# Two-layer feed-forward and attention, convolution, S5 mixer network

A Trainium2 kernel in Tile, and a series of changes to it. Each change is traced through the code, then its result is given.

Each of two layers runs `ffn1`, `mixer` and `ffn2` on a residual `self.x` held in SBUF, with features on the 128 partitions and 256 time columns along the free axis. Weights arrive in chunks, most of them split into high and low parts; TensorE accumulates products in PSUM banks, and VectorE and ScalarE evacuate and transform them. `norm_block` gathers squares of the residual in `self.acc`, and `norm_end` turns them into the row factor `rb` that later multiplies the products. All instructions from `self.nc` go into `Recorder`, whose `add` derives predecessors from overlapping regions (`hist`) and from slot rings (`first`, `users`). `schedule` orders the operations by priced list scheduling, and `flush` emits them in that order, with the framework supplying the semaphores.

## The inputs

The reference program's inputs, by name, type and shape:

~~~text
x: float32 [1, 256, 1024]
ffn1_norm: float32 [2, 1024]
ffn1_w_up: float32 [2, 1024, 5632]
ffn1_w_down: float32 [2, 2816, 1024]
mix_norm: float32 [2, 1024]
w_in: float32 [2, 1024, 5376]
b_gate: float32 [2, 3072]
s5_lambda_re: float32 [2, 16, 64]
s5_lambda_im: float32 [2, 16, 64]
s5_log_dt: float32 [2, 16]
s5_b_re: float32 [2, 16, 64, 16]
s5_b_im: float32 [2, 16, 64, 16]
s5_c_re: float32 [2, 16, 16, 64]
s5_c_im: float32 [2, 16, 16, 64]
s5_d: float32 [2, 256]
s5_w_glu: float32 [2, 256, 512]
w_br_s5: float32 [2, 256, 1024]
attn_q_gain: float32 [2, 64]
attn_k_gain: float32 [2, 64]
attn_rel_bias: float32 [2, 8, 257]
w_br_attn: float32 [2, 512, 1024]
conv_w_dw: float32 [2, 31, 256]
conv_b_dw: float32 [2, 256]
conv_ln_g: float32 [2, 256]
conv_ln_b: float32 [2, 256]
w_br_conv: float32 [2, 256, 1024]
w_out: float32 [2, 1024, 1024]
ffn2_norm: float32 [2, 1024]
ffn2_w_up: float32 [2, 1024, 5632]
ffn2_w_down: float32 [2, 2816, 1024]
~~~

## The kernel

This version passes the check below. Parts that the changes do not touch are left out, as marked.

~~~python
from contextlib import ExitStack
import numpy as np
import concourse.bass as bass
import concourse.tile as tile
from concourse import mybir
from concourse._compat import with_exitstack
from concourse.masks import make_identity
F32 = mybir.dt.float32
F32R = mybir.dt.float32r
I32 = mybir.dt.int32
AF = mybir.ActivationFunctionType
ALU = mybir.AluOpType
AX = mybir.AxisListType
PSUM = bass.MemoryType.PSUM
L, P, T, DM, DFF = 2, 128, 256, 1024, 2816
KD, KF = DM // P, DFF // P
EPS = 1e-6
NH, HD = 8, 64
CW = 31
U0, Q0, K0, V0, Z0, G0 = 0, 2, 6, 10, 14, 18
CHT = 8
MAGIC = 12582912.0
TWO_PI = 6.283185307179586
# ... lines 24 to 28 left out
LOG2E = float(1.0 / np.log(2.0))
def _cols(name, nk, cols):
    return [(name, k, c) for c in cols for k in range(nk)]
GLU = 4
def plan():
    out = []
    for l in range(L):
        for f in ("ffn1", "ffn2"):
            o = []
            if not out:
                o += [(f + "_w_up", k, c) for k in range(KD) for c in (0, KF, 1, KF + 1)]
            for i in range(2 if not out else 0, KF):
                o += _cols(f + "_w_up", KD, (i, KF + i))
            o += _cols(f + "_w_down", KF - 1, (0, 1)) + [(f + "_w_down", KF - 1, c) for c in (0, 1)]
            o += _cols(f + "_w_down", KF, range(2, KD))
            if f == "ffn1":
                o += _cols("w_in", KD, (U0, U0 + 1, Z0, Z0 + 2, Z0 + 1, Z0 + 3))
                for c0 in (Q0, K0, V0):
                    o += [("w_in", k, c0 + c) for k in range(KD) for c in range(4)]
                o += _cols("w_in", KD, range(G0, G0 + 24))
                o += _cols("w_br_attn", 4, range(KD))
                o += _cols("w_br_conv", 2, range(GLU))
                o += _cols("s5_w_glu", 2, (0, 2, 1, 3))
                o += _cols("w_br_conv", 2, range(GLU, KD))
                o += _cols("w_br_s5", 2, range(KD))
                o += _cols("w_out", KD, range(KD))
            out += [(l,) + t for t in o]
    return out
NATIVE = ("w_br_conv", "s5_w_glu", "w_br_s5")
PLAN = plan()
INDEX = {t: i for i, t in enumerate(PLAN)}
NCH = -(-len(PLAN) // CHT)
PCOLS = {}
_n = 0
for _name, _w in (("g1", 8), ("gm", 8), ("g2", 8), ("bg", 24), ("dw", 62), ("db", 2), ("lg", 2), ("lb", 2),
                  ("sd", 2), ("lre", 8), ("lim", 8), ("ldt", 8), ("qg", 1), ("kg", 1),
                  ("ct", 512)):
    PCOLS[_name] = (_n, _n + _w)
    _n += _w
NPC, NSM = _n, PCOLS["ct"][0]
TMP = dict(ev=4, th=3, sq=2, sa=2, sc=2, mc=4, s=2, pt=2, cv=2, jk=2)
BANKS = dict(mm=3, at=2, y=1, pq=1, ax=1)
class Op:
    __slots__ = ("eng", "cost", "lat", "rank", "call", "succ", "npred", "preds", "ready", "start", "seq")
def _aps(vals):
    return [v for v in vals if isinstance(v, bass.AP)]
class Engine:
    def __init__(self, rec, real, eng):
        self._r, self._real, self._e = rec, real, eng
    def __getattr__(self, name):
        fn = getattr(self._real, name)
        def call(*args, **kw):
            self._r.add(self._e, name, fn, args, kw)
        return call
class Recorder:
    def __init__(self, nc):
        self.ops, self.hist, self.rank = [], {}, 0
        self.open = None
        self.rings, self.users, self.first = {}, {}, {}
        self.tensor = Engine(self, nc.tensor, "pe")
        self.vector = Engine(self, nc.vector, "dve")
        self.scalar = Engine(self, nc.scalar, "act")
        self.sync = Engine(self, nc.sync, "sp")
        self.gpsimd = Engine(self, nc.gpsimd, "pool")
    def tile(self, pool, tag, bufs, shape, dt, name):
        t = pool.tile(shape, dt, name=name, tag=tag, bufs=bufs)
        key = t.tensor.name
        ring = self.rings.setdefault((id(pool), tag), [])
        ring.append(key)
        if len(ring) > bufs:
            self.first[key] = ring[-1 - bufs]
        return t
    @staticmethod
    def region(ap):
        if not hasattr(ap.tensor, "tag"):
            return None
        dims = [tuple(d) for d in ap.ap]
        step = max(dims[0][0], 1)
        p0, f0 = divmod(ap.offset, step)
        if ap.space == PSUM:
            return ap.tensor.name, 0, P, 0, 1 << 30
        return ap.tensor.name, p0, p0 + dims[0][1], f0, f0 + sum(a * (n - 1) for a, n in dims[1:]) + 1
    def together(self):
        self.open = Op()
        self.open.call = None
    def apart(self):
        self.open = None
    def add(self, eng, name, fn, args, kw):
        more = self.open is not None and self.open.call is not None
        if self.open is not None:
            assert eng == "pe"
            op = self.open
        else:
            op = Op()
        if more:
            op.call.append((fn, args, kw))
        else:
            op.eng, op.call, op.rank, op.seq = eng, [(fn, args, kw)], self.rank, len(self.ops)
            if eng == "pe" and op.rank > 0:
                op.rank = -1
            op.succ, op.npred, op.cost, op.preds = [], 0, 0.0, {}
        outs = _aps([kw.get("out", args[0] if args else None), kw.get("accum_out")])
        ins = _aps(list(args[0 if "out" in kw else 1:]) + [v for k, v in kw.items() if k not in ("out", "accum_out")])
        cost, op.lat = self.price(eng, name, outs, ins, kw)
        op.cost += cost
        preds = {}
        for aps, write in ((ins, False), (outs, True)):
            for ap in aps:
                r = self.region(ap)
                if r is None:
                    continue
                if write and r[0] in self.first:
                    for o in self.users.get(self.first[r[0]], ()):
                        preds[o.seq] = o
                h = self.hist.setdefault(r[0], [])
                keep = []
                for e in h:
                    q, o, w = e
                    hit = o is not op and q[1] < r[2] and r[1] < q[2] and q[3] < r[4] and r[3] < q[4]
                    if hit and (write or w):
                        preds[o.seq] = o
                    if not (hit and write and q[1] >= r[1] and q[2] <= r[2] and q[3] >= r[3] and q[4] <= r[4]):
                        keep.append(e)
                keep.append((r, op, write))
                self.hist[r[0]] = keep
                self.users.setdefault(r[0], []).append(op)
        for q, o in preds.items():
            if q not in op.preds and o is not op:
                op.preds[q] = o
                o.succ.append(op)
                op.npred += 1
        if not more:
            self.ops.append(op)
    @staticmethod
    def price(eng, name, outs, ins, kw):
        n = 1
        for d in list(outs[0].ap)[1:]:
            n *= d[1]
        if name == "dma_start":
            return (max(0.5, 1.43e-3 * n), 2.0) if eng == "sp" else (1.0, 2.0 + 2.5e-3 * n)
        if eng == "pe":
            if name == "transpose":
                return 0.1, 0.2
            if n == 1:
                return 0.224, 0.2
            if kw["rhs"].dtype != F32R or n < 256:
                rows = outs[0].partition_size()
                return max(n / 2370.0 * 4 * rows / P, 0.03), 0.2
            return n / 2240.0 + 0.006, 0.2
        scal = 0.06 if any(a.free_size() == 1 for a in ins) and n > 1 else 0
        psum = any(a.space == PSUM for a in outs + ins)
        if eng == "act":
            return 0.12 + n / 1200.0 + scal + (0.1 if kw.get("accum_out") is not None else 0), 0.2
        if name == "reciprocal":
            return 0.06 + 8 * n / 960.0, 0.16
        if name == "tensor_reduce":
            n = 1
            for d in list(ins[0].ap)[1:]:
                n *= d[1]
        fast = name in ("tensor_scalar", "tensor_copy") and not psum
        rate = 1920.0 if fast else 480.0 if name == "tensor_tensor_scan" else 960.0
        return 0.068 + scal + n / rate + (0.06 if kw.get("accum_out") is not None else 0), 0.16
    def schedule(self):
        import heapq
        engs = ("pe", "dve", "act", "sp", "pool")
        free = dict.fromkeys(engs, 0.0)
        wait = {e: [] for e in engs}
        can = {e: [] for e in engs}
        for op in self.ops:
            op.ready = 0.0
            if op.npred == 0:
                heapq.heappush(wait[op.eng], (0.0, op.seq, op))
        order = []
        left = len(self.ops)
        while left:
            best = None
            for e in engs:
                t = free[e]
                if not can[e]:
                    if not wait[e]:
                        continue
                    t = max(t, wait[e][0][0])
                if best is None or t < best[0]:
                    best = (t, e)
            t, e = best
            soon = [r for r, _, op in wait[e][:4] if t < r < t + 0.2 and op.rank == -2]
            if soon:
                free[e] = min(soon)
                continue
            while wait[e] and wait[e][0][0] <= t:
                _, q, op = heapq.heappop(wait[e])
                heapq.heappush(can[e], (op.rank, q, op))
# ... lines 221 to 225 left out
            for s in op.succ:
# ... lines 227 to 231 left out
                if s.npred == 0:
                    heapq.heappush(wait[s.eng], (s.ready, s.seq, s))
        self.length = max(free.values())
        return order
    def flush(self, tc):
        with tc.manual_schedule():
            for op in self.schedule():
                for fn, args, kw in op.call:
                    fn(*args, **kw)
X_LOADS = {(0, 0): (0, 1), (0, 512): (1, 2), (1, 0): (2, 4), (2, 0): (4, 8)}
MARGIN, AUX_MARGIN = 0.3, 0.8
WARM = 5
RAW = 3
RANKS = (1, 2, 3)
class Builder:
    def __init__(self, ctx, tc, x_d, w_d, p_d, s_d, b_d, out_d):
        self.tc, self.real, self.nc = tc, tc.nc, Recorder(tc.nc)
        self.x_d, self.w_d, self.p_d, self.s_d, self.b_d, self.out_d = x_d, w_d, p_d, s_d, b_d, out_d
        pool = lambda name, bufs=1, **kw: ctx.enter_context(tc.tile_pool(name=name, bufs=bufs, **kw))
        self.const = pool("const")
        self.res = pool("res")
        self.chunk = pool("chunk")
        self.big = pool("big")
        self.tp = pool("tp")
        self.sm = pool("sm", 2)
        self.ps = pool("ps", space=PSUM)
        self.chunks = {}
        self.fetched = 0
        self.uid = 0
    def nm(self, s):
        self.uid += 1
        return f"{s}_{self.uid}"
    def tile(self, pool, shape, dt, tag, bufs=1):
        return self.nc.tile(pool, tag, bufs, shape, dt, self.nm(tag))
    def tmp(self, tag, w=T):
        return self.tile(self.tp, [P, w], F32, tag, TMP[tag])
    def small(self, w, s="s", dt=F32):
        return self.tile(self.sm, [P, w], dt, f"{s}{w}", 1 if w in (8, 24) else 2)
    def bank(self, tag="mm"):
        return self.tile(self.ps, [P, 512], F32, tag, BANKS[tag])
    def rank(self, r):
        self.nc.rank = r
    def fetch(self, upto):
        nc = self.nc
        while self.fetched <= min(upto, NCH - 1):
            c = self.fetched
            n = min(CHT, len(PLAN) - c * CHT) * P
            if PLAN[c * CHT][1] in NATIVE:
                raw = self.tile(self.chunk, [P, CHT * P], F32, "lo", 4)
# ... lines 281 to 284 left out
            raw = self.tile(self.chunk, [P, CHT * P], F32, "raw", RAW)
            hi = self.tile(self.chunk, [P, CHT * P], F32R, "hi", 4)
            lo = self.tile(self.chunk, [P, CHT * P], F32R, "lo", 4)
# ... lines 288 to 297 left out
    def wt(self, key, n=1):
        i = INDEX[key]
        c, o = divmod(i, CHT)
        self.fetch(c + 2)
        hi, lo = self.chunks[c]
        s = slice(o * P, (o + n) * P)
        return hi[:, s], None if lo is None else lo[:, s]
    def prod(self, out, keys, ops, ks, start, stop):
        nc = self.nc
        for n, k in enumerate(ks):
            wh, wl = self.wt(keys(k))
            if wl is None:
                nc.tensor.matmul(out, lhsT=wh, rhs=ops[:, k, :], start=start and n == 0,
                                 stop=stop and n == len(ks) - 1)
                continue
            if not isinstance(ops, tuple):
                last = stop and n == len(ks) - 1
                both = lambda: nc.tensor.matmul(out, lhsT=wh, rhs=ops[:, k, :, :].rearrange("p r t -> p (r t)"),
                                                start=start and n == 0, stop=last)
                if not last:
                    both()
                nc.tensor.matmul(out[:, :T], lhsT=wl, rhs=ops[:, k, 0, :], start=False, stop=False)
                if last:
                    both()
                continue
            xh, xl = ops[0][:, k, :], ops[1][:, k, :]
            nc.tensor.matmul(out, lhsT=wh, rhs=xh, start=start and n == 0, stop=False)
            nc.tensor.matmul(out, lhsT=wh, rhs=xl, start=False, stop=False)
            nc.tensor.matmul(out, lhsT=wl, rhs=xh, start=False, stop=stop and n == len(ks) - 1)
    def block(self, out, l, name, c, ops, nk, lo=0, hi=None):
        hi = nk if hi is None else hi
        self.prod(out, lambda k: (l, name, k, c), ops, range(lo, hi), lo == 0, hi == nk)
    def quad(self, outs, l, name, cs, ops, nk):
        for k in range(nk):
            for o, c in zip(outs, cs):
                self.block(o, l, name, c, ops, nk, k, k + 1)
    def pair(self, outs, l, name, cs, ops, nk):
        for o, c in zip(outs, cs):
            self.block(o, l, name, c, ops, nk, 0, nk - 1)
        for o, c in zip(outs, cs):
            self.block(o, l, name, c, ops, nk, nk - 1, nk)
    def rsqrt(self, v, w):
        nc = self.nc
        y = self.small(w, "y")
        t = self.small(w, "nt")
        nc.vector.tensor_scalar(out=y.bitcast(I32), in0=v.bitcast(I32), scalar1=-0.5, scalar2=float(0x5F3759DF),
                                op0=ALU.mult, op1=ALU.add)
        for _ in range(3):
            nc.vector.tensor_tensor(out=t, in0=y, in1=y, op=ALU.mult)
            nc.vector.scalar_tensor_tensor(out=t, in0=t, scalar=-0.5, in1=v, op0=ALU.mult, op1=ALU.mult)
            nc.vector.scalar_tensor_tensor(out=y, in0=t, scalar=1.5, in1=y, op0=ALU.add, op1=ALU.mult)
        return y
    def col_rsqrt(self, terms, inv_n, eps=EPS):
        nc = self.nc
        ps = self.bank("ax")
        for t in range(2):
            for n, a in enumerate(terms):
                nc.tensor.matmul(ps[:, t:t + 1], lhsT=a[:, t * P:(t + 1) * P], rhs=self.ones[:, :1],
                                 start=n == 0, stop=n == len(terms) - 1)
        v = self.small(2, "v")
        nc.vector.tensor_scalar(out=v, in0=ps[:, :2], scalar1=inv_n, scalar2=eps, op0=ALU.mult, op1=ALU.add)
        return self.rsqrt(v, 2)
    def spread(self, rc, out):
        nc = self.nc
        dg = self.tmp("sq")
        for t in range(2):
            nc.vector.tensor_scalar(out=dg[:, t * P:(t + 1) * P], in0=self.ident, scalar1=rc[:, t:t + 1],
                                    scalar2=None, op0=ALU.mult)
        ps = self.bank("ax")
        nc.tensor.matmul(ps[:, :T], lhsT=self.ones, rhs=dg, start=True, stop=True)
        nc.scalar.copy(out=out, in_=ps[:, :T])
    def norm_start(self, gname, l):
        self.acc = self.tile(self.res, [P, T], F32, "acc")
        self.x2 = self.tile(self.res, [P, KD, 2, T], F32R, "x2")
        self.xh, self.xl = self.x2[:, :, 0, :], self.x2[:, :, 1, :]
        self.g = self.par(l, gname)
    def norm_block(self, j, rank=0):
        nc = self.nc
        x = self.x[:, j, :]
        g = self.g[:, j:j + 1]
        nc.scalar.activation(out=self.xh[:, j, :], in_=x, func=AF.Copy, scale=g)
        nc.vector.scalar_tensor_tensor(out=self.xl[:, j, :], in0=x, scalar=g, in1=self.xh[:, j, :].bitcast(F32),
                                       op0=ALU.mult, op1=ALU.subtract)
        self.rank(rank)
        if j == 0:
            nc.scalar.activation(out=self.acc, in_=x, func=AF.Square)
        else:
            sq = self.tmp("sq")
            nc.scalar.activation(out=sq, in_=x, func=AF.Square)
            nc.vector.tensor_tensor(out=self.acc, in0=self.acc, in1=sq, op=ALU.add)
        self.rank(0)
    def norm_end(self):
        self.rank(-2)
        self.rc = self.col_rsqrt([self.acc], 1.0 / DM)
        self.rb = self.tile(self.res, [P, T], F32, "rb")
        self.spread(self.rc, self.rb)
        self.rank(0)
    def par(self, l, name):
        a, b = PCOLS[name]
        return self.params[l][:, a:b]
    def ffn(self, l, name, after=None, fill=()):
        nc = self.nc
        up, down = name + "_w_up", name + "_w_down"
        a2 = self.tile(self.big, [P, KF, 2, T], F32R, "AB")
        fill = list(fill)
        first = l == 0 and name == "ffn1"
        turn = iter(("mm", "mm", "mm", "at", "at", "pq", "y") * KF)
        pq = []
        for i in range(KF):
            if i == 0 and first:
                pq = [self.bank(next(turn)) for _ in range(4)]
                self.quad(pq, l, up, (0, KF, 1, KF + 1), self.x2, KD)
                self.norm_end()
            elif i == 0:
                pq = [self.bank(next(turn)) for _ in range(2)]
                self.pair(pq, l, up, (0, KF), self.x2, KD)
                self.norm_end()
            elif not pq:
                pq = [self.bank(next(turn)) for _ in range(2)]
                for o, c in zip(pq, (i, KF + i)):
                    self.block(o, l, up, c, self.x2, KD)
            rb = self.rb
            t, u = self.tmp("ev"), self.tmp("ev")
            for v in (t, u):
                ps = pq.pop(0)
                nc.scalar.copy(out=v, in_=ps[:, T:])
                nc.vector.tensor_tensor(out=v, in0=ps[:, :T], in1=v, op=ALU.add)
            nc.vector.tensor_tensor(out=t, in0=t, in1=rb, op=ALU.mult)
            th = self.tmp("th")
            nc.scalar.activation(out=th, in_=t, func=AF.Tanh, scale=0.5)
            nc.vector.scalar_tensor_tensor(out=t, in0=th, scalar=1.0, in1=t, op0=ALU.add, op1=ALU.mult)
            nc.vector.tensor_tensor(out=t, in0=t, in1=u, op=ALU.mult)
            nc.scalar.copy(out=a2[:, i, 0, :], in_=t)
            nc.vector.tensor_tensor(out=a2[:, i, 1, :], in0=t, in1=a2[:, i, 0, :].bitcast(F32), op=ALU.subtract)
            if i == 0:
                self.rank(4)
                for f in fill:
                    f()
                self.rank(0)
        if after is not None:
            self.norm_start(*after)
        def evac(j, ps):
            t = self.tmp("ev")
            nc.scalar.copy(out=t, in_=ps[:, T:])
            nc.vector.tensor_tensor(out=t, in0=ps[:, :T], in1=t, op=ALU.add)
            nc.vector.scalar_tensor_tensor(out=t, in0=t, scalar=0.25, in1=rb, op0=ALU.mult, op1=ALU.mult)
            nc.vector.tensor_tensor(out=self.x[:, j, :], in0=self.x[:, j, :], in1=t, op=ALU.add)
            if after is not None:
                self.norm_block(j)
            else:
                nc.sync.dma_start(out=self.out_d[:, j, :], in_=self.x[:, j, :])
# ... lines 449 to 477 left out
    def s5_tables(self, l):
# ... lines 479 to 484 left out
        def small_part():
            st["tab"] = self.tile(self.big, [P, 8, 2, T], F32, "tbl")
            st["cos"], st["sin"] = (st["tab"][:, :, r, :] for r in range(2))
            st["ct"] = self.tile(self.big, [P, 512], F32, "ct")
            nc.sync.dma_start(out=st["ct"], in_=self.p_d[l, :, NSM:])
            bs = st["bs"] = self.tile(self.big, [P, 8, 2, P], F32R, "bs")
# ... lines 491 to 498 left out
            lr = self.tile(self.res, [P, 8], F32, "lr")
# ... lines 500 to 504 left out
            mag = self.tile(self.res, [P, 8], F32, "mag")
# ... lines 506 to 513 left out
            f = self.tile(self.res, [P, 8], F32, "f")
            fh = self.tile(self.res, [P, 8], F32, "fh")
            fl = self.tile(self.res, [P, 8], F32, "fl")
# ... lines 517 to 522 left out
        def angle(j):
            w, q = self.tmp("sa", 2 * T)[:, :T], self.tmp("sc", 2 * T)[:, :T]
            ts(out=w, in0=self.iota, scalar1=st["fh"][:, j:j + 1], scalar2=None, op0=ALU.mult)
            ts(out=q, in0=self.iota, scalar1=st["f"][:, j:j + 1], scalar2=MAGIC, op0=ALU.mult, op1=ALU.add)
            stt(out=w, in0=q, scalar=MAGIC, in1=w, op0=ALU.subtract, op1=ALU.subtract)
            t = st["sin"][:, j, :]
            stt(out=t, in0=self.iota, scalar=st["fl"][:, j:j + 1], in1=w, op0=ALU.mult, op1=ALU.subtract)
            m = self.tmp("mc", 2 * T)[:, :T]
            ts(out=m, in0=t, scalar1=0.25, scalar2=-1.0, op0=ALU.is_gt, op1=ALU.mult)
            stt(out=st["cos"][:, j, :], in0=t, scalar=0.25, in1=m, op0=ALU.add, op1=ALU.add)
            ts(out=t, in0=t, scalar1=0.5, scalar2=-0.5, op0=ALU.min, op1=ALU.max)
        for j in range(8):
            steps.append(lambda j=j: angle(j))
        def sines():
            for h in range(2):
                t = st["tab"][:, 4 * h:4 * h + 4, :, :].rearrange("p j r s -> p (j r s)")
                nc.scalar.activation(out=t, in_=t, func=AF.Sin, scale=6.283185)
        steps.append(sines)
        def coefs():
            lr, li, mag = st["lr"], self.par(l, "lim"), st["mag"]
            ar, ai, den, cr, ci, t = (self.small(8, s) for s in ("ar", "ai", "den", "cr", "ci", "ct"))
            tt(out=ar, in0=st["cos"][:, :, 1:2].rearrange("p j o -> p (j o)"), in1=mag, op=ALU.mult)
            ts(out=ar, in0=ar, scalar1=1.0, scalar2=None, op0=ALU.subtract)
# ... lines 546 to 559 left out
            cc = self.tile(self.res, [P, 8, 3, 32], F32, "cc")
            t2 = self.tmp("sa", 2 * T)[:, :T].rearrange("p (j c) -> p j c", j=8)
            b = lambda v: v.unsqueeze(2).broadcast_to([P, 8, 32])
            tt(out=cc[:, :, 0, :], in0=c4[:, :, 0, :], in1=b(cr), op=ALU.mult)
            tt(out=t2, in0=c4[:, :, 1, :], in1=b(ci), op=ALU.mult)
            tt(out=cc[:, :, 0, :], in0=cc[:, :, 0, :], in1=t2, op=ALU.subtract)
            ts(out=cc[:, :, 1, :], in0=cc[:, :, 0, :], scalar1=-1.0, scalar2=None, op0=ALU.mult)
            tt(out=cc[:, :, 2, :], in0=c4[:, :, 0, :], in1=b(ci), op=ALU.mult)
            tt(out=t2, in0=c4[:, :, 1, :], in1=b(cr), op=ALU.mult)
            stt(out=cc[:, :, 2, :], in0=cc[:, :, 2, :], scalar=-1.0, in1=t2, op0=ALU.mult, op1=ALU.subtract)
            st["cc"] = cc
        steps.append(coefs)
        return steps
    def mixer(self, l, after):
        nc = self.nc
        tt, ts = nc.vector.tensor_tensor, nc.vector.tensor_scalar
        stt, act = nc.vector.scalar_tensor_tensor, nc.scalar.activation
        ops = (self.xh, self.xl)
        st = self.s5
        pu = [self.bank(), self.bank()]
        self.pair([p[:, :T] for p in pu], l, "w_in", (U0, U0 + 1), ops, KD)
        self.norm_end()
        rb, rc = self.rb, self.rc
        u = self.tile(self.big, [P, 2, T], F32, "u")
        uh = self.tile(self.big, [P, 2, T], F32R, "gh")
        ul = self.tile(self.big, [P, 2, T], F32R, "gl")
        us = []
        for b in range(2):
            tt(out=u[:, b, :], in0=pu[b][:, :T], in1=rb, op=ALU.mult)
            self.split(u[:, b, :], uh[:, b, :], ul[:, b, :])
        y_ps = {}
        def s5_states(j):
            if j % 4 == 0:
                t = self.tile(self.big, [P, 4, T], F32R, "us")
                for q in range(4):
                    for n, part in enumerate((uh, ul, uh)):
                        dst, src = t[32 * n:32 * n + 32, q, :], part[32 * q:32 * q + 32, j // 4, :]
                        if j == 0:
                            nc.scalar.copy(out=dst, in_=src.bitcast(F32))
                        else:
                            nc.gpsimd.dma_start(out=dst, in_=src)
                us.append(t)
            ps = self.bank("pq")
            for r in range(2):
                nc.tensor.matmul(ps[:, r * T:(r + 1) * T], lhsT=st["bs"][:96, j, r, :], rhs=us[-1][:96, j % 4, :],
                                 start=True, stop=True)
            b3 = lambda a: a.unsqueeze(1).broadcast_to([P, 2, T])
            v3 = lambda a: a.rearrange("p (r t) -> p r t", r=2)
            tab = st["tab"][:, j, :, :]
            cosj, sinj = tab[:, 0, :], tab[:, 1, :]
            a, c = self.tmp("sa", 2 * T), self.tmp("sc", 2 * T)
            tt(out=v3(a), in0=v3(ps), in1=b3(cosj), op=ALU.mult)
            tt(out=v3(c), in0=v3(ps), in1=b3(sinj), op=ALU.mult)
# ... lines 613 to 615 left out
            for r in range(2):
                nc.vector.tensor_tensor_scan(out=z[:, r * T:(r + 1) * T],
                                             data0=st["mag"][:, j:j + 1].broadcast_to([P, T]),
                                             data1=a[:, r * T:(r + 1) * T], initial=0.0, op0=ALU.mult, op1=ALU.add)
            mc = self.tmp("mc", 2 * T)
            tt(out=v3(mc), in0=v3(z), in1=b3(cosj), op=ALU.mult)
            tt(out=tab, in0=v3(z), in1=b3(sinj), op=ALU.mult)
            mcs.append(mc)
            if j % 4 == 3:
                b = j // 4
                if b == 0:
                    y_ps[0] = self.bank("y")
                cc = st["cc"]
                nc.together()
# ... lines 630 to 638 left out
        def s5_gelu(b):
            y = self.tmp("sa", 2 * T)[:, :T]
            stt(out=y, in0=u[:, b, :], scalar=self.par(l, "sd")[:, b:b + 1], in1=y_ps[0][:, b * T:(b + 1) * T],
                op0=ALU.mult, op1=ALU.add)
            t = self.tmp("sc", 2 * T)[:, :T]
            act(out=t, in_=y, func=AF.Square)
            ts(out=t, in0=t, scalar1=0.044715, scalar2=1.0, op0=ALU.mult, op1=ALU.add)
            tt(out=t, in0=t, in1=y, op=ALU.mult)
            act(out=t, in_=t, func=AF.Tanh, scale=0.7978845608028654)
            if not ge:
                ge["y"] = self.tile(self.big, [P, 2, T], F32, "gh")
            stt(out=ge["y"][:, b, :], in0=t, scalar=1.0, in1=y, op0=ALU.add, op1=ALU.mult)
        hp = self.tile(self.big, [P, 2, CW - 1 + T], F32, "hp")
# ... lines 652 to 662 left out
        vn = self.tile(self.big, [P, 2, 512], F32, "vn")
        qkT, nats = {}, {}
        ab = self.tile(self.big, [P, 2 * KF * T], F32, "AB")
        bias, gth = ab[:, :20 * T], ab[:, 20 * T:].rearrange("p (b t) -> p b t", b=24)
        nc.sync.dma_start(out=bias[:, :NH * 384], in_=self.b_d[l])
        for n, (c0, what) in enumerate(((Q0, "q"), (K0, "k"), (V0, "v"))):
            ps = [self.bank("mm" if what == "k" else "at") for _ in range(2)]
            for k in range(KD):
                wh, wl = self.wt((l, "w_in", k, c0), 4)
                for t in range(2):
                    s = slice(t * P, (t + 1) * P)
                    ah, al = self.xh[:, k, s], self.xl[:, k, s]
                    nc.tensor.matmul(ps[t], lhsT=ah, rhs=wh, start=k == 0, stop=False)
                    nc.tensor.matmul(ps[t], lhsT=ah, rhs=wl, start=False, stop=False)
                    nc.tensor.matmul(ps[t], lhsT=al, rhs=wh, start=False, stop=k == KD - 1)
            if what == "v":
                for t in range(2):
                    act(out=vn[:, t, :], in_=ps[t], func=AF.Copy, scale=rc[:, t:t + 1])
                continue
            nat = self.tile(self.big, [P, 2, 512], F32, "nat", 2)
            for t in range(2):
                act(out=nat[:, t, :], in_=ps[t], func=AF.Copy, scale=rc[:, t:t + 1])
            nats[what] = nat
        for k in range(KD):
            t = self.tmp("ev")
            stt(out=t, in0=self.x[:, k, :], scalar=self.g[:, k:k + 1], in1=rb, op0=ALU.mult, op1=ALU.mult)
            self.split(t, self.xh[:, k, :], self.xl[:, k, :])
        dw = self.par(l, "dw")
        db = self.small(2, "db")
        ts(out=db, in0=self.par(l, "db"), scalar1=2.0, scalar2=None, op0=ALU.mult)
        cv = self.tile(self.big, [P, 2, T], F32, "cv")
        def conv_taps(a, b):
            for i in range(a, b):
                for q in range(2):
                    w = dw[:, q * CW + i:q * CW + i + 1]
                    if i == 0:
                        ts(out=cv[:, q, :], in0=hp[:, q, :T], scalar1=w, scalar2=db[:, q:q + 1],
                           op0=ALU.mult, op1=ALU.add)
                    else:
                        stt(out=cv[:, q, :], in0=hp[:, q, i:i + T], scalar=w, in1=cv[:, q, :],
                            op0=ALU.mult, op1=ALU.add)
        def conv_norm():
            ps = self.bank("ax")
            for q in range(2):
                nc.tensor.matmul(ps[:, :T], lhsT=self.ones, rhs=cv[:, q, :], start=q == 0, stop=q == 1)
            sq = []
            for q in range(2):
                stt(out=cv[:, q, :], in0=ps[:, :T], scalar=-1.0 / 256, in1=cv[:, q, :], op0=ALU.mult, op1=ALU.add)
                s = self.tmp("cv")
                act(out=s, in_=cv[:, q, :], func=AF.Square)
                sq.append(s)
            r = self.col_rsqrt(sq, 1.0 / 256, 4.0 * EPS)
            rl = self.tmp("cv")
            self.spread(r, rl)
            hg = self.small(4, "hg")
            ts(out=hg[:, :2], in0=self.par(l, "lg"), scalar1=0.5, scalar2=None, op0=ALU.mult)
            ts(out=hg[:, 2:], in0=self.par(l, "lb"), scalar1=0.5, scalar2=None, op0=ALU.mult)
            for q in range(2):
                tt(out=cv[:, q, :], in0=cv[:, q, :], in1=rl, op=ALU.mult)
            for q in range(2):
                th, v = self.tmp("cv"), self.tmp("cv")
                act(out=th, in_=cv[:, q, :], func=AF.Tanh, scale=hg[:, q:q + 1], bias=hg[:, 2 + q:3 + q])
                ts(out=v, in0=cv[:, q, :], scalar1=self.par(l, "lg")[:, q:q + 1],
                   scalar2=self.par(l, "lb")[:, q:q + 1], op0=ALU.mult, op1=ALU.add)
                stt(out=cv[:, q, :], in0=th, scalar=1.0, in1=v, op0=ALU.add, op1=ALU.mult)
        self.rank(1)
        for what in "qk":
            nat = nats[what]
            ss = self.small(16, "ss")
            for i in range(16):
                act(out=self.tmp("jk", HD), in_=nat[:, i // 8, i % 8 * HD:(i % 8 + 1) * HD], func=AF.Square,
                    accum_out=ss[:, i:i + 1])
            ts(out=ss, in0=ss, scalar1=1.0 / HD, scalar2=EPS, op0=ALU.mult, op1=ALU.add)
            r = self.rsqrt(ss, 16)
            for i in range(16):
# ... lines 738 to 742 left out
            if what == "q":
                g8 = self.small(1, "g8")
                ts(out=g8, in0=gain, scalar1=HD ** -0.5, scalar2=None, op0=ALU.mult)
                gain = g8
            for hp2 in range(2):
                pst = self.bank("at")
                for a in range(4):
                    h, t = 2 * hp2 + a // 2, a % 2
                    nc.tensor.transpose(pst[:, a * P:(a + 1) * P], nat[:, t, h * P:(h + 1) * P], self.ident)
                act(out=tr[:, 2 * hp2:2 * hp2 + 2, :].rearrange("p h t -> p (h t)"), in_=pst, func=AF.Copy,
                    scale=gain)
            qkT[what] = tr
        self.rank(0)
        ath = self.tile(self.big, [P, 4, T], F32R, "nat", 2)
        atl = self.tile(self.big, [P, 4, T], F32R, "nat", 2)
        def heads(hp2):
            q, k = qkT["q"], qkT["k"]
            blocks = ((0, 128), (128, 256))
            pss = [self.bank("at") for _ in range(2)]
            nc.together()
            for c, (o, w) in enumerate(blocks):
# ... lines 764 to 825 left out
        def conv_block(j):
            ps = self.bank(("mm", "at", "mm", "at", "mm")[j % 5])
            self.block(ps[:, :T], l, "w_br_conv", j, cv, 2)
            t = self.tmp("ev")
            stt(out=t, in0=gth[:, 16 + j, :], scalar=1.0, in1=ps[:, :T], op0=ALU.add, op1=ALU.mult)
            stt(out=mg[:, j, :], in0=t, scalar=0.5, in1=mg[:, j, :], op0=ALU.mult, op1=ALU.add)
        for j in range(GLU):
            conv_block(j)
        so = self.tile(self.big, [P, 2, T], F32, "u")
# ... lines 835 to 843 left out
        m2 = self.tile(self.big, [P, 2, KD, T], F32R, "tbl")
# ... lines 845 to 853 left out
        def evac(j, ps):
            stt(out=self.x[:, j, :], in0=ps, scalar=0.5, in1=self.x[:, j, :], op0=ALU.mult, op1=ALU.add)
            self.norm_block(j)
# ... lines 857 to 864 left out
    def split(self, src, hi, lo):
        self.nc.scalar.copy(out=hi, in_=src)
        self.nc.vector.tensor_tensor(out=lo, in0=src, in1=hi.bitcast(F32), op=ALU.subtract)
    def warm_up(self):
        nc = self.real
        nc.scalar.activation(out=self.iota[:, :1], in_=self.iota[:, :1], func=AF.Tanh)
        ps = self.bank()
        z = self.iota.bitcast(mybir.dt.bfloat16)
        for _ in range(WARM):
            nc.tensor.matmul(ps, lhsT=z[:, :P], rhs=z, start=True, stop=True)
    def load_x(self, j0, j1):
        o = slice(NSM + j0 * T if j0 else 0, NSM + j1 * T)
        self.nc.sync.dma_start(out=self.px[:, o], in_=self.x_d[:, o])
    def build(self):
        nc = self.nc
        px = self.px = self.const.tile([P, NSM + KD * T], F32, name="px")
        par1 = self.const.tile([P, NSM], F32, name="par1")
        self.params = [px[:, :NSM], par1]
        self.x = px[:, NSM:].rearrange("p (j t) -> p j t", j=KD)
        self.iota = self.const.tile([P, T], F32, name="iota")
# ... lines 885 to 888 left out
        self.ident = self.const.tile([P, P], F32, name="ident")
        make_identity(self.real, self.ident)
        self.ones = self.const.tile([P, P], F32, name="ones")
# ... lines 892 to 903 left out
def kernel_body(ctx: ExitStack, tc: tile.TileContext, x_d, w_d, p_d, s_d, b_d, out_d):
    Builder(ctx, tc, x_d, w_d, p_d, s_d, b_d, out_d).build()
def layout(inputs):
# ... lines 907 to 913 left out
    for l in range(L):
        def put(name, a):
            a0, b0 = PCOLS[name]
            p[l, :, a0:b0] = a.reshape(P, b0 - a0)
# ... lines 918 to 930 left out
        put("qg", np.tile(inp["attn_q_gain"][l], 2))
        put("kg", np.tile(inp["attn_k_gain"][l], 2))
# ... lines 933 to 949 left out
def build_program():
    import concourse.bacc as _bacc
    nc = _bacc.Bacc("TRN2", target_bir_lowering=False, num_devices=1)
    shapes = (("in_x", (P, NSM + KD * T)), ("in_w", (NCH, P, CHT * P)), ("in_p", (L, P, NPC)), ("in_s", (L, 96, 2048)),
              ("in_b", (L, P, NH * 384)))
    args = [nc.dram_tensor(n, s, F32, kind="ExternalInput").ap() for n, s in shapes]
    args.append(nc.dram_tensor("out_x", (P, KD, T), F32, kind="ExternalOutput").ap())
    with tile.TileContext(nc) as tc:
        kernel_body(tc, *args)
    return nc
def kernel(**inputs):
    from concourse.bass_utils import run_bass_kernel_spmd as _run
    arrays = layout(inputs)
    nc = build_program()
    r = _run(nc, [arrays], core_ids=[0])
    y = r.results[0]["out_x"]
    return np.ascontiguousarray(y.transpose(2, 1, 0)).reshape(1, T, DM)
~~~

## The check

Each version is built for the chip and then run in the instruction-level simulator with its race detector on. The run must end, and the outputs must be finite and agree with the reference within bounds. A version can fail by a data race (a PSUM bank conflict among them), a semaphore race, a deadlock, NaN or inf, wrong values, a read of memory that it has not written, or a refusal by the build. The simulator fills memory that was never written with NaN and refuses most reads of bytes that still belong to an earlier tile. Tile gives a tile its slot at its first write; tiles of one tag take their slots in the order in which the code first writes them, while other ready work may be reordered; a deadlock over slots is found when the kernel is built.

## Change 1, to the kernel above

~~~diff
--- before.py
+++ after.py
@@ -386,11 +386,25 @@
             nc.scalar.activation(out=sq, in_=x, func=AF.Square)
             nc.vector.tensor_tensor(out=self.acc, in0=self.acc, in1=sq, op=ALU.add)
         self.rank(0)
-    def norm_end(self):
+    def row_rsqrt(self, terms, inv_n, eps, out):
+        nc = self.nc
+        ps = self.bank("ax")
+        for n, a in enumerate(terms):
+            nc.tensor.matmul(ps[:, :T], lhsT=self.ones, rhs=a, start=n == 0, stop=n == len(terms) - 1)
+        v, t = self.tmp("sq"), self.tmp("sq")
+        nc.vector.tensor_scalar(out=v, in0=ps[:, :T], scalar1=inv_n, scalar2=eps, op0=ALU.mult, op1=ALU.add)
+        nc.vector.tensor_scalar(out=out, in0=v, scalar1=-0.5, scalar2=None, op0=ALU.mult)
+        nc.vector.tensor_tensor(out=t, in0=out, in1=out, op=ALU.mult)
+        nc.vector.scalar_tensor_tensor(out=t, in0=t, scalar=-0.5, in1=v, op0=ALU.mult, op1=ALU.mult)
+        nc.vector.scalar_tensor_tensor(out=out, in0=t, scalar=1.5, in1=out, op0=ALU.add, op1=ALU.mult)
+    def norm_end(self, cols=False):
         self.rank(-2)
-        self.rc = self.col_rsqrt([self.acc], 1.0 / DM)
         self.rb = self.tile(self.res, [P, T], F32, "rb")
-        self.spread(self.rc, self.rb)
+        if cols:
+            self.rc = self.col_rsqrt([self.acc], 1.0 / DM)
+            self.spread(self.rc, self.rb)
+        else:
+            self.row_rsqrt([self.acc], 1.0 / DM, EPS, self.rb)
         self.rank(0)
     def par(self, l, name):
         a, b = PCOLS[name]
@@ -578,7 +592,7 @@
         st = self.s5
         pu = [self.bank(), self.bank()]
         self.pair([p[:, :T] for p in pu], l, "w_in", (U0, U0 + 1), ops, KD)
-        self.norm_end()
+        self.norm_end(cols=True)
         rb, rc = self.rb, self.rc
         u = self.tile(self.big, [P, 2, T], F32, "u")
         uh = self.tile(self.big, [P, 2, T], F32R, "gh")
@@ -711,9 +725,8 @@
                 s = self.tmp("cv")
                 act(out=s, in_=cv[:, q, :], func=AF.Square)
                 sq.append(s)
-            r = self.col_rsqrt(sq, 1.0 / 256, 4.0 * EPS)
-            rl = self.tmp("cv")
-            self.spread(r, rl)
+            rl = self.tmp("th")
+            self.row_rsqrt(sq, 1.0 / 256, 4.0 * EPS, rl)
             hg = self.small(4, "hg")
             ts(out=hg[:, :2], in0=self.par(l, "lg"), scalar1=0.5, scalar2=None, op0=ALU.mult)
             ts(out=hg[:, 2:], in0=self.par(l, "lb"), scalar1=0.5, scalar2=None, op0=ALU.mult)
~~~

The change adds `row_rsqrt`, which forms the reciprocal root across a full row from a linear start and one refinement step, and uses it in `norm_end`, except for the mixer, and in `conv_norm`. Two things are to be checked: whether `out` in `row_rsqrt` ends close enough to one over the root of `v`, and whether `rl` in a `"th"` slot stays intact until its last read.

The start is `out` = -0.5·`v`. The next three lines give `t` = `out`², then `t` = -0.125·`v`³, then `out` = -0.5·`v`·(1.5 - 0.125·`v`³). At `v` = 1 this is -0.6875 where 1 belongs; at `v` = 100 it is about 6.2e6 where 0.1 belongs. So `out` is no reciprocal root, and for large `v` it grows as `v`⁴/16.

`rl` takes one of three "th" slots. Both reads, `in1=rl`, are recorded in `conv_norm` with no further "th" tile made there, and a later tile's writes take as predecessors the `users` of the tile three before it. `rl` stays intact.

Layer 0's `ffn1` first gets a wrong but finite `rb`. `conv_norm` then scales `cv` by the wrong `rl`; `stt(out=cv[:, q, :], in0=th, scalar=1.0, in1=v, ...)` does not bound it, and `conv_block` and the mixer's `evac` carry it into `self.x`. In the `norm_end` of that layer's `ffn2`, columns with mean square above about 1.4e13 push -0.125·`v`³ past fp32's range (above about 3.7e19 already `out`²), and the "sq" tile `t` holds infinities.

Verdict: it produces NaN or inf.

Result: the version produced NaN or inf.

~~~text
NonfiniteError: sq_870_963 has 25728 nonfinite elements, 78.515625%
~~~

## Change 2, to the kernel above

~~~diff
--- before.py
+++ after.py
@@ -337,16 +337,17 @@
         for o, c in zip(outs, cs):
             self.block(o, l, name, c, ops, nk, nk - 1, nk)
     def rsqrt(self, v, w):
-        nc = self.nc
         y = self.small(w, "y")
-        t = self.small(w, "nt")
+        self.newton(v, y, self.small(w, "nt"))
+        return y
+    def newton(self, v, y, t):
+        nc = self.nc
         nc.vector.tensor_scalar(out=y.bitcast(I32), in0=v.bitcast(I32), scalar1=-0.5, scalar2=float(0x5F3759DF),
                                 op0=ALU.mult, op1=ALU.add)
         for _ in range(3):
             nc.vector.tensor_tensor(out=t, in0=y, in1=y, op=ALU.mult)
             nc.vector.scalar_tensor_tensor(out=t, in0=t, scalar=-0.5, in1=v, op0=ALU.mult, op1=ALU.mult)
             nc.vector.scalar_tensor_tensor(out=y, in0=t, scalar=1.5, in1=y, op0=ALU.add, op1=ALU.mult)
-        return y
     def col_rsqrt(self, terms, inv_n, eps=EPS):
         nc = self.nc
         ps = self.bank("ax")
@@ -386,11 +387,21 @@
             nc.scalar.activation(out=sq, in_=x, func=AF.Square)
             nc.vector.tensor_tensor(out=self.acc, in0=self.acc, in1=sq, op=ALU.add)
         self.rank(0)
-    def norm_end(self):
+    def row_rsqrt(self, a, inv_n, eps, out):
+        nc = self.nc
+        ps = self.bank("ax")
+        nc.tensor.matmul(ps[:, :T], lhsT=self.ones, rhs=a, start=True, stop=True)
+        v, t = self.tmp("sq"), self.tmp("sq")
+        nc.vector.tensor_scalar(out=v, in0=ps[:, :T], scalar1=inv_n, scalar2=eps, op0=ALU.mult, op1=ALU.add)
+        self.newton(v, out, t)
+    def norm_end(self, cols=False):
         self.rank(-2)
-        self.rc = self.col_rsqrt([self.acc], 1.0 / DM)
         self.rb = self.tile(self.res, [P, T], F32, "rb")
-        self.spread(self.rc, self.rb)
+        if cols:
+            self.rc = self.col_rsqrt([self.acc], 1.0 / DM)
+            self.spread(self.rc, self.rb)
+        else:
+            self.row_rsqrt(self.acc, 1.0 / DM, EPS, self.rb)
         self.rank(0)
     def par(self, l, name):
         a, b = PCOLS[name]
@@ -578,7 +589,7 @@
         st = self.s5
         pu = [self.bank(), self.bank()]
         self.pair([p[:, :T] for p in pu], l, "w_in", (U0, U0 + 1), ops, KD)
-        self.norm_end()
+        self.norm_end(cols=True)
         rb, rc = self.rb, self.rc
         u = self.tile(self.big, [P, 2, T], F32, "u")
         uh = self.tile(self.big, [P, 2, T], F32R, "gh")
~~~

The change moves the refinement loop into `newton` and lets `norm_end`, outside the mixer, compute `rb` directly on a full row through `row_rsqrt`. Two things are to be checked: whether the `"sq"` tiles `v` and `t` and the single `"rb"` slot are written only after their earlier tiles' last uses, and whether nothing needs a fresh `self.rc` where `norm_end` runs without `cols`.

`TMP` gives "sq" two slots. `norm_block` makes seven "sq" tiles per norm, each added into `self.acc`; the matmul with `rhs=a` reads `self.acc`, so all seven are consumed before `v` is written. `v` and `t` fill the two slots and `row_rsqrt` makes no third. A later "sq" tile's writes take the `users` of the tile two before it as predecessors, which covers every read of `v` and `t` in `newton`.

"rb" has one slot. Its new first write is `out=y.bitcast(I32)`, and `add` makes every recorded user of the earlier "rb" tile a predecessor. Readers of the new tile follow the third round's full-width write through `hist`. The matmul with `self.ones` puts each column's sum in every row, so `newton` refines the same `v` that a column held, with the same three rounds.

Of the two factors, the printed lines of `ffn` take only `self.rb`. `self.rc` is read in `mixer`, at `rb, rc = self.rb, self.rc`, directly after `self.norm_end(cols=True)` has set it, so that read is always fresh.

Verdict: it passes the check.

Result: the version passed the check.

## Change 3, on top of change 2

~~~diff
--- before.py
+++ after.py
@@ -337,17 +337,16 @@
         for o, c in zip(outs, cs):
             self.block(o, l, name, c, ops, nk, nk - 1, nk)
     def rsqrt(self, v, w):
+        nc = self.nc
         y = self.small(w, "y")
-        self.newton(v, y, self.small(w, "nt"))
-        return y
-    def newton(self, v, y, t):
-        nc = self.nc
+        t = self.small(w, "nt")
         nc.vector.tensor_scalar(out=y.bitcast(I32), in0=v.bitcast(I32), scalar1=-0.5, scalar2=float(0x5F3759DF),
                                 op0=ALU.mult, op1=ALU.add)
         for _ in range(3):
             nc.vector.tensor_tensor(out=t, in0=y, in1=y, op=ALU.mult)
             nc.vector.scalar_tensor_tensor(out=t, in0=t, scalar=-0.5, in1=v, op0=ALU.mult, op1=ALU.mult)
             nc.vector.scalar_tensor_tensor(out=y, in0=t, scalar=1.5, in1=y, op0=ALU.add, op1=ALU.mult)
+        return y
     def col_rsqrt(self, terms, inv_n, eps=EPS):
         nc = self.nc
         ps = self.bank("ax")
@@ -387,13 +386,17 @@
             nc.scalar.activation(out=sq, in_=x, func=AF.Square)
             nc.vector.tensor_tensor(out=self.acc, in0=self.acc, in1=sq, op=ALU.add)
         self.rank(0)
-    def row_rsqrt(self, a, inv_n, eps, out):
+    def row_rsqrt(self, terms, inv_n, eps, out):
         nc = self.nc
         ps = self.bank("ax")
-        nc.tensor.matmul(ps[:, :T], lhsT=self.ones, rhs=a, start=True, stop=True)
+        for n, a in enumerate(terms):
+            nc.tensor.matmul(ps[:, :T], lhsT=self.ones, rhs=a, start=n == 0, stop=n == len(terms) - 1)
         v, t = self.tmp("sq"), self.tmp("sq")
         nc.vector.tensor_scalar(out=v, in0=ps[:, :T], scalar1=inv_n, scalar2=eps, op0=ALU.mult, op1=ALU.add)
-        self.newton(v, out, t)
+        nc.vector.tensor_scalar(out=out, in0=v, scalar1=-0.5, scalar2=None, op0=ALU.mult)
+        nc.vector.tensor_tensor(out=t, in0=out, in1=out, op=ALU.mult)
+        nc.vector.scalar_tensor_tensor(out=t, in0=t, scalar=-0.5, in1=v, op0=ALU.mult, op1=ALU.mult)
+        nc.vector.scalar_tensor_tensor(out=out, in0=t, scalar=1.5, in1=out, op0=ALU.add, op1=ALU.mult)
     def norm_end(self, cols=False):
         self.rank(-2)
         self.rb = self.tile(self.res, [P, T], F32, "rb")
@@ -401,7 +404,7 @@
             self.rc = self.col_rsqrt([self.acc], 1.0 / DM)
             self.spread(self.rc, self.rb)
         else:
-            self.row_rsqrt(self.acc, 1.0 / DM, EPS, self.rb)
+            self.row_rsqrt([self.acc], 1.0 / DM, EPS, self.rb)
         self.rank(0)
     def par(self, l, name):
         a, b = PCOLS[name]
~~~

The change folds `newton` back into `rsqrt`, and has `row_rsqrt` take a list of terms and compute its result from a linear start with one refinement step. Two things are to be checked: whether `out` reaches one over the root of `v` for the values that `norm_end` supplies, and whether the `start` and `stop` flags over `terms` make `ps[:, :T]` the complete sum.

`row_rsqrt` sets `out` = -0.5·`v` without the integer view and the constant `0x5F3759DF` that `rsqrt` uses. One step follows: `t` = 0.25·`v`², then `t` = -0.125·`v`³, then `out` = -0.5·`v`·(1.5 - 0.125·`v`³). At `v` = 1 this gives -0.6875 for 1, at 4 it gives 13 for 0.5, and at 100 about 6.2e6 for 0.1.

The list is `[self.acc]`, so its single matmul has both `start` and `stop` true and `ps[:, :T]` is the complete sum. The flags hold; the root does not.

Both FFNs of layer 0 use this `rb`, and each applies it twice: on the gate, `in0=t, in1=rb`, and in `evac`. At `v` = 100 the pair contributes 3.9e13 in place of 0.01, and `evac` adds the product to `self.x`, which no printed line rescales. At the `norm_end` of layer 1's `ffn1` the columns' mean squares exceed about 1.4e13. There -0.125·`v`³ leaves fp32's range, as `out`² already does above about 3.7e19, and `t`, a "sq" tile, becomes infinite.

Verdict: it produces NaN or inf.

Result: the version produced NaN or inf.

~~~text
NonfiniteError: sq_1211_1304 has 32768 nonfinite elements, 100%
~~~
